# A change to a kernel

A Trainium2 kernel in raw Bass. Each change is traced through the code before it is run; then its result is given, and at the end why.

## The inputs

From the reference program:

~~~python
D_MODEL = 1024
BATCH = 1
SEQ = 1024
DEPTH = 1
DEC_BATCH = 8
DEC_SEQ = 8
PAST_LEN = 256
PAGE_SIZE = 128
A_PATTERNS = ((128, 1), (512, 4), (2048, 16))
A_GROUPS = 3
A_HEADS = 4
A_HEAD_DIM = 128
A_GROUP_WIDTH = A_HEADS * A_HEAD_DIM
A_WIDTH = A_HEADS * A_HEAD_DIM
B_HEADS = 8
B_KEY_DIM = D_MODEL // B_HEADS
B_VAL_DIM = D_MODEL // B_HEADS
B_KEY_WIDTH = B_HEADS * B_KEY_DIM
B_WIDTH = B_HEADS * B_VAL_DIM
B_CHUNK = 64
C_WINDOWS = (2, 4, 8, 16)
C_GROUPS = 4
C_GROUP_DIM = 128
C_WIDTH = C_GROUPS * C_GROUP_DIM
C_HIST = 15
N_BRANCH = 3
EPS = 1e-6
NEG = -1e30
IN_SPLITS = (A_GROUPS * A_GROUP_WIDTH, A_GROUPS * A_GROUP_WIDTH, A_GROUPS * A_GROUP_WIDTH, A_WIDTH,
             B_KEY_WIDTH, B_KEY_WIDTH, B_WIDTH, B_WIDTH, C_WIDTH, C_WIDTH, N_BRANCH * D_MODEL)
IN_WIDTH = 13312
F32 = jnp.float32
kernel_name = 'hybrid_dilated_hgrn2_pool_decode_step'
_drawn_inputs = setup_inputs
def setup_inputs(seed: int = 0) -> dict:
    key = jax.random.key(seed)
    ks = jax.random.split(key, 24)
    def nrm(k, shape, scale):
        return jax.random.normal(k, shape, F32) * scale
    inp = {}
    inp['x_prompt'] = nrm(ks[0], (BATCH, SEQ, D_MODEL), 1.0)
    inp['x_sample'] = nrm(ks[1], (DEC_BATCH, DEC_SEQ, D_MODEL), 1.0)
    for i, (win, _) in enumerate(A_PATTERNS):
        inp['cache_kv_w%d' % win] = nrm(ks[2 + i], (DEPTH, DEC_BATCH, min(win, PAST_LEN), 2, A_HEADS, A_HEAD_DIM), 1.0)
    inp['state_hgrn'] = nrm(ks[5], (DEPTH, DEC_BATCH, B_HEADS, B_KEY_DIM, B_VAL_DIM), 0.5)
    inp['state_pool'] = nrm(ks[6], (DEPTH, DEC_BATCH, C_HIST, C_WIDTH), 1.0)
    inp['norm_pre'] = 1.0 + nrm(ks[7], (DEPTH, D_MODEL), 0.02)
    inp['norm_post'] = 1.0 + nrm(ks[8], (DEPTH, D_MODEL), 0.02)
    inp['w_in'] = nrm(ks[9], (DEPTH, D_MODEL, IN_WIDTH), D_MODEL ** -0.5)
    inp['hgrn_lb_logits'] = nrm(ks[10], (DEPTH, B_KEY_WIDTH), 0.5)
    inp['hgrn_norm'] = 1.0 + nrm(ks[11], (DEPTH, B_VAL_DIM), 0.02)
    inp['pool_w'] = nrm(ks[12], (DEPTH, C_GROUPS, C_GROUP_DIM, C_GROUP_DIM), C_GROUP_DIM ** -0.5)
    inp['pool_scale'] = 1.0 + nrm(ks[13], (DEPTH, C_WIDTH), 0.1)
    inp['w_br_a'] = nrm(ks[14], (DEPTH, A_WIDTH, D_MODEL), A_WIDTH ** -0.5)
    inp['w_br_b'] = nrm(ks[15], (DEPTH, B_WIDTH, D_MODEL), B_WIDTH ** -0.5)
    inp['w_br_c'] = nrm(ks[16], (DEPTH, C_WIDTH, D_MODEL), C_WIDTH ** -0.5)
    inp['w_out'] = nrm(ks[17], (DEPTH, D_MODEL, D_MODEL), D_MODEL ** -0.5)
    return inp
def setup_inputs(seed=0):
    import zlib
    import numpy as np
    out = dict(_drawn_inputs(seed))
    spreads = {}
    factors = {}
    for name, (base, spread) in spreads.items():
        noise = np.random.default_rng([zlib.crc32(name.encode()), seed]).standard_normal(out[name].shape)
        drawn = base * np.exp(spread * noise) if base else spread * noise
        out[name] = __import__('jax').numpy.asarray(drawn.astype(out[name].dtype))
    for name, factor in factors.items():
        out[name] = (out[name] * factor).astype(out[name].dtype)
    return out
~~~

## The kernel

This version passes the check below. Parts that the changes do not touch are left out, as marked.

~~~python
import concourse.bass as bass
from concourse import mybir
from contextlib import ExitStack
F32 = mybir.dt.float32
F32R = mybir.dt.float32r
I32 = mybir.dt.int32
ALU = mybir.AluOpType
ACT = mybir.ActivationFunctionType
AX = mybir.AxisListType
D = 1024
P = 128
KO = D // P
# ... lines 13 to 15 left out
NT = SEQ + NS
# ... lines 17 to 20 left out
AH, BH, CG, AG = 4, 8, 4, 3
GROUP = AH * P
HIST = 15
WINDOWS = (2, 4, 8, 16)
COL_AQ, COL_AK, COL_AV, COL_AG = 0, 3 * GROUP, 6 * GROUP, 9 * GROUP
COL_BQ = COL_AG + GROUP
COL_BF, COL_BI, COL_BG = COL_BQ + D, COL_BQ + 2 * D, COL_BQ + 3 * D
COL_CU = COL_BG + D
COL_CG = COL_CU + GROUP
COL_MG = COL_CG + GROUP
CHUNKS = ((0, 384), (384, 384), (768, NT - 768))
NCH = len(CHUNKS)
SLOTS = 2
Y_A, Y_C = BH, BH + AH
# ... lines 35 to 74 left out
def build(nc, A, OUT):
    ctx = ExitStack()
    with ctx:
        def sb(name, shape, dt=F32, scope=ctx):
            return scope.enter_context(nc.sbuf_tensor(name, list(shape), dt))
        def sem(name, scope):
            h = lot[0].enter_context(nc.semaphore(name))
            taken.append(h.num)
            return h
        lot, taken = [ExitStack()], []
        def fresh_semaphores():
# ... lines 86 to 97 left out
            lot[0].close()
            lot[0] = ExitStack()
# ... lines 100 to 106 stand in the diff
        psum = ctx.enter_context(nc.psum_tensor("psum", [P, 8, 512], F32))
        ident = sb("ident", (P, P))
# ... lines 109 to 123 left out
        def col(w, at):
            return w[:, :, bass.ds(at, P)]
        def nc_sem(name):
            return ctx.enter_context(nc.semaphore(name))
        class Conveyor:
# ... lines 129 to 132 left out
            def __init__(self, tag, scope, misc_banks, units):
# ... lines 134 to 140 left out
                self.held_sp = sem(f"{tag}_held_sp", scope)
# ... lines 142 to 144 left out
            def load(self, sp, u, s, src):
                sp.wait_ge(self.split_done, u + (self.u0 + 1))
                sp.sem_inc(self.held_sp, 1)
# ... lines 148 to 157 left out
            def project(self, pe, u, s, c, nko, hi, lo, each=None, half=None):
                t0, n = CHUNKS[c]
                if each is None:
# ... lines 161 to 164 left out
                if half is not None:
# ... lines 166 to 171 left out
                for step in steps:
                    w, x, k = step
                    if w is w_hi and each is not None:
                        pe.wait_ge(each[0 if x is hi else 1], k + 1)
                    if w is w_lo and k == 0 and c == 0:
                        pe.wait_ge(self.split_done, u + (1 + SLOTS + self.u0))
                    mm = pe.matmul(psum[:, c, 0:n], w[:, s, k, :], x[:, k, t0:t0 + n],
                                   start=step is first, stop=step is last)
# ... lines 180 to 183 left out
            def empty(self, act, u, c, dst, func, raw=None):
                t0, n = CHUNKS[c]
                self.projected(act, u, c)
                if raw is not None:
                    act.activation(raw[:, t0:t0 + n], psum[:, c, 0:n], ACT.Copy)
                act.activation(dst[:, t0:t0 + n], psum[:, c, 0:n], func).then_inc(self.bank_free, 1)
            def emptied(self, eng, u, c=NCH - 1):
                eng.wait_ge(self.bank_free, u * NCH + (c + 1 + NCH + NCH * self.u0))
# ... lines 192 to 228 left out
        def empty_ext(cv, act, u, c, x):
# ... lines 230 to 233 left out
            else:
                act.activation(x[:, HIST + t0:EXT], psum[:, c, 0:SEQ - t0], ACT.Copy)
                act.activation(samples(x)[:, :, HIST:SEXT],
# ... lines 237 to 243 stand in the diff
            scope = ExitStack()
            with scope:
# ... lines 246 to 282 left out
                raw = [w_raw, flat[2][:, 0:2 * D].rearrange("p (s k m) -> p s k m", s=2, k=KO)]
# ... lines 284 to 296 left out
                copied = sem("g_bank_copied", scope)
                summed = sem("g_bank_summed", scope)
# ... lines 299 to 305 stand in the diff
                def quarter(x, a, b):
                    return x[:, a * HK:(a + 1) * HK, b * HN:(b + 1) * HN]
# ... lines 308 to 315 left out
                def place(n, r):
                    return 7 * n + ORDER.index(r)
# ... lines 318 to 324 left out
                def block_of(n, u, half):
                    return raw[n % 2][:, u, half * HK:(half + 1) * HK, :]
# ... lines 327 to 332 left out
                def by_class(n, x, t0, end):
                    step = (1, 4, 8)[ROWS[(n - GATE_PAIRS) // 2][1]] if n >= GATE_PAIRS else 1
                    return x[:, 0:SEQ].rearrange("p (r m) -> p r m", r=step)[:, :, t0 // step:end // step]
                def in_order(n, x, w):
                    step = (1, 4, 8)[ROWS[(n - GATE_PAIRS) // 2][1]] if n >= GATE_PAIRS else 1
# ... lines 338 to 360 left out
                with nc.Block() as block:
                    @block.sync
                    def _(sp):
# ... lines 364 to 373 left out
                        for dst, src in ((band[:, :], A["c_band"]), (pair[:, :], A["c_pair"]),
                                         (h_norm[:, :], A["hgrn_norm"].rearrange("a p -> p a")),
                                         (p_scale[:, :], A["pool_scale"][0].rearrange("(g p) -> p g", p=P))):
                            sp.dma_start(dst, src, allow_slow_non_contiguous=True).then_inc(const_in, 16)
# ... lines 378 to 380 left out
                        for n in range(PAIRS):
# ... lines 382 to 385 left out
                            if n < GATE_PAIRS:
                                at = COL_MG + (D + 4 * P + 2 * P * n if n < 2 else
                                               2 * P * (n - 2) if n < 6 else 2 * D + 2 * P * (n - 6))
                            else:
                                at = ROWS[(n - GATE_PAIRS) // 2][0] + (n - GATE_PAIRS) % 2 * 2 * P
                            for u in range(2):
                                sp.dma_start(raw[n % 2][:, u, :, :], col(w_in, at + u * P)).then_inc(raw_in[n % 2], 16)
                        weights_ready(sp, 7 * (PAIRS - 1) - 1)
# ... lines 394 to 397 left out
                    def _(pool):
# ... lines 399 to 401 left out
                        for n in range(1, PAIRS):
# ... lines 403 to 410 left out
                        for s in range(SLOTS):
                            pool.wait_ge(done, 14 * PAIRS - 4 + 4 * s)
                            cv.split(pool, SLOTS + s, s, 1, KO)
                    @block.tensor
                    def _(pe):
# ... lines 416 to 437 left out
                        for n in range(PAIRS):
                            for r in ORDER:
                                m = place(n, r)
                                hi, lo, ready = moving(r)
                                if n == 0 and r == 0:
                                    cv.emptied(pe, 1)
                                for j in range(2):
# ... lines 445 to 458 left out
                                    if n == 0 and ready is not None and j == 0:
# ... lines 460 to 464 left out
                                    for at, (w, x, k) in enumerate(steps):
                                        if w is w_lo and k == 0 and j == 0:
                                            weights_ready(pe, m)
                                        if n == 0 and ready is not None and x is lo and k == 0 and j == 0:
# ... lines 469 to 473 left out
                        for c in range(NCH):
                            if c == NCH - 1:
                                pe.wait_ge(copied, 8 * PAIRS)
                            cv.project(pe, SLOTS, 0, c, KO, x_hi, x_lo)
                    @block.scalar
                    def _(act):
# ... lines 480 to 504 left out
                        def copy(dst, n, r, j, func=ACT.Copy):
                            product_done(act, n, r, j)
                            return act.activation(dst, bank(n, r, j), func).then_inc(copied, 1)
# ... lines 508 to 517 left out
                        act.activation(q0[:, 0:t0], q0[:, 0:t0], ACT.Sigmoid).then_inc(closed, 1)
# ... lines 519 to 523 left out
                        act.dma_start(gates_d[0], q0[:, :]).then_inc(first_out, 16)
# ... lines 525 to 532 left out
                        act.dma_start(gates_d[1], q0[:, :]).then_inc(first_out, 16)
# ... lines 534 to 543 left out
                        for n in range(PAIRS):
# ... lines 545 to 550 left out
                            if n < GATE_PAIRS:
                                act.activation(outs[0], outs[0], ACT.Sigmoid).then_inc(closed, 1)
                                act.wait_ge(closed, 2 * n + 2)
                            act.dma_start(gates_d[2 * n + 2], outs[0]).then_inc(out[0], 16)
                            act.wait_ge(summed, 6 * n + 6)
                            if n < GATE_PAIRS:
                                act.activation(outs[1][:, HN:NT], outs[1][:, HN:NT], ACT.Sigmoid).then_inc(closed, 1)
# ... lines 558 to 566 left out
                            act.dma_start(gates_d[2 * n + 3], outs[1]).then_inc(out[1], 16)
# ... lines 568 to 572 left out
                        for r in range(2):
                            act.wait_ge(out[r], 16 * PAIRS)
                    @block.vector
                    def _(dve):
# ... lines 577 to 599 left out
                        def differ(name, dst, x, y, needs):
                            dve.wait_ge(t_full, FULLS[needs])
                            dve.tensor_tensor(dst, x, y, ALU.subtract).then_inc(t_full, 1)
# ... lines 603 to 690 left out
        def prefetch(sp, dsts, srcs, done):
            for dst, src in zip(dsts, srcs):
                sp.dma_start(dst[:, :], src).then_inc(done, 16)
        def final_phase(bufs, gt):
            U_B, U_AC = SLOTS, SLOTS + KO
            UNITS = SLOTS + 3 * KO
            G_B, G_A, G_C = -2, 6, 14
            scope = ExitStack()
            with scope:
# ... lines 700 to 766 left out
                with nc.Block() as block:
                    @block.sync
                    def _(sp):
                        def weights(u):
                            t = (u - U_AC) // 2
                            src = col(w_br["b"], (u - U_B) * P) if u < U_AC else col(w_br["ac"[u % 2]], t * P)
                            cv.load(sp, u, u % 2, src)
# ... lines 774 to 783 left out
                        for t in range(KO):
# ... lines 785 to 791 left out
                            sp.dma_start(gt[t % 2][:, :], gates_d[at]).then_inc(gate_in[t % 2], 16)
# ... lines 793 to 796 left out
                        for t in range(KO):
# ... lines 798 to 807 left out
                            if t == LAST:
                                for s in range(SLOTS):
                                    sp.wait_ge(cv.split_done, UNITS - SLOTS + s + (cv.u0 + 1 + SLOTS))
                                    first_weights(s, 0)
                            sp.wait_ge(a_used, t + 1)
                            if t < LAST:
                                sp.dma_start(gt[0][:, :], gates_d[G_A + t + 1]).then_inc(gate_in[0], 16)
# ... lines 815 to 817 left out
                            if t < LAST:
                                sp.dma_start(mt[:, :], merged_d[t + 1]).then_inc(rows_in, 16)
                                sp.wait_ge(c_used, t + 1)
                                sp.dma_start(gt[1][:, :], gates_d[G_C + t + 1]).then_inc(gate_in[1], 16)
# ... lines 822 to 1072 left out
        def hgrn_phase(ext, p_gate, p_graw, then):
            tag = "b"
            UNITS = 4
            POOL_AT = (COL_CU, COL_CG, COL_CU + P, COL_CU + 2 * P)
            scope = ExitStack()
            with scope:
# ... lines 1079 to 1087 left out
                gate = sb("b_gate", (P, NT), F32, scope)
# ... lines 1089 to 1112 left out
                gate_ready = sem("b_gate_ready", scope)
# ... lines 1114 to 1117 left out
                y_out = sem("b_y_out", scope)
# ... lines 1119 to 1122 left out
                M, MISC = {}, 0
# ... lines 1124 to 1128 left out
                HP = P // 2
# ... lines 1130 to 1141 left out
                with nc.Block() as block:
                    @block.sync
                    def _(sp):
                        for dst, src in ((level[:, :, :], A["c_level"]), (own_row[:, :], A["c_own_row"]),
                                         (own_col[:, :, :], A["c_own_col"])):
                            sp.dma_start(dst, src).then_inc(const_in, 16)
# ... lines 1148 to 1161 left out
                    def _(act):
                        act.sem_inc(stored, 32)
                        act.sem_inc(y_ready, 1)
                        act.sem_inc(y_out, 16)
# ... lines 1166 to 1179 left out
                        def store_y(i):
                            act.wait_ge(y_ready, i + 2)
                            act.dma_start(y_d[bass.ds(i, 1)].rearrange("o p t -> p (o t)"), gate[:, :])\
                                .then_inc(y_out, 16)
# ... lines 1184 to 1188 left out
                        with act.Fori(0, BH - 1) as i:
# ... lines 1190 to 1201 left out
                            act.wait_ge(gate_ready, i + 1)
# ... lines 1203 to 1218 left out
                        act.wait_ge(y_out, 16 * BH + 16)
                    @block.tensor
                    def _(pe):
# ... lines 1222 to 1326 left out
                        for c in range(NCH - 1):
                            cv.project(pe, BH * UNITS + len(POOL_AT), 0, c, KO, x_hi, x_lo)
                    @block.vector
                    def _(dve):
# ... lines 1331 to 1335 left out
                        with dve.Fori(0, BH) as i:
                            ch.loop(i * CHAIN, CHAIN)
                            u, m0 = i * UNITS, i * MISC
                            def take(n):
                                if n > 0:
                                    cv.copied(dve, m0, M[f"p{n}"] - 1)
                                for m, (b0, nb, w) in enumerate(level_uses(n)):
# ... lines 1343 to 1360 left out
                                    for r in range(0, w, HP):
                                        dst = halves(att[r:r + HP, b0:b0 + nb, r:r + HP])
                                        msk = halves(level[r:r + HP, n:n + 1, r:r + HP]).broadcast_to([HP, nb, nx, hf])
                                        src = bank[r:r + HP, 0:nb * HP // 2].rearrange("p (a x m) -> p a x m", a=nb, m=hf)
                                        ins = dve.copy_predicated(dst, msk, src)
# ... lines 1366 to 1386 left out
                            def rows_to(dst, m):
                                for q, (b0, nb) in enumerate(spans):
                                    bank = cv.filled(dve, m0, m + q)
                                    w = P if q < 2 else NS
                                    dve.tensor_copy(dst[0:w, b0:b0 + nb, :], bank[0:w, 0:nb * P]
                                                    .rearrange("p (a b) -> p a b", b=P)).then_inc(cv.misc_free, 1)
                            cv.emptied(dve, u)
                            ch.link(dve.tensor_scalar(ff[:, :], f_new[:, :], one_lb[:, bass.ds(i, 1)],
                                                      lb[:, bass.ds(i, 1)], ALU.mult, ALU.add))
# ... lines 1396 to 1411 left out
                            cv.emptied(dve, u + 3)
                            dve.wait_ge(y_out, i * 16 + 16)
                            dve.tensor_tensor(gate[:, :], g_new[:, :], g_raw[:, :], ALU.mult)\
                                .then_inc(gate_ready, 1)
# ... lines 1416 to 1419 left out
                            for t in range(TILES):
                                if t % 4 == 0:
                                    bank = cv.filled(dve, m0, M["ds"] + t // 4)
# ... lines 1423 to 1430 left out
                                if t == 3:
                                    ins.then_inc(cv.misc_free, 1)
                                    cv.copied(dve, m0, M["ds"])
# ... lines 1434 to 1437 left out
                            cv.copied(dve, m0, M["ds"] + 1)
# ... lines 1439 to 1463 left out
                            dve.wait_ge(gate_ready, i + 1)
                            for q, (b0, nb) in enumerate(spans):
# ... lines 1466 to 1468 left out
                                dve.scalar_tensor_tensor(out=gate[:, ts], in0=bank[:, 0:n], scalar=h_norm[:, :],
                                                         in1=gate[:, ts], op0=ALU.mult, op1=ALU.mult)\
                                    .then_inc(cv.misc_free, 1)
                            cv.copied(dve, m0, M["y"] + 2)
# ... lines 1473 to 1479 stand in the diff
            with scope:
                cv = Conveyor("a", scope, (3, 4, 7), AH * UNITS)
# ... lines 1482 to 1484 left out
                gate = sb("a_gate", (P, NT), F32, scope)
                graw = sb("a_gate_raw", (P, NT), F32, scope)
                T_COLS = [[P] + [2 * P] * 7, [P, 2 * P] * 4, [P] * 8]
                T_AT, at = [], 0
                for g in range(AG):
                    row = []
                    for w in T_COLS[g]:
                        row.append(at)
                        at += w
                    T_AT.append(row)
# ... lines 1495 to 1505 left out
                yt = graw
# ... lines 1507 to 1512 left out
                kh = sb("s_k", (P, AG, NS), F32, scope)
# ... lines 1514 to 1549 left out
                y_out = sem("a_y_out", scope)
                chain = sem("a_chain", scope)
                CHAIN = 23
                spans = ((0, 4), (4, 4), (8, 1))
                COLS = [COL_AQ, COL_AK, COL_AQ + GROUP, COL_AK + GROUP, COL_AQ + 2 * GROUP,
# ... lines 1555 to 1564 stand in the diff
                M_P = [37] + [40 + n for n in range(8)]
                V_OUT = 16 * 6
# ... lines 1567 to 1585 left out
                def load_rows(sp, dst, b, which, hd, done):
                    c = [x[b, :, which, hd, :] for x in caches]
                    sp.dma_start(dst[:, 0:1, :], c[0].rearrange("(n p) o e -> p n (o e)", p=P)).then_inc(done, 16)
                    sp.dma_start(dst[:, 1:3, :], c[1].rearrange("(n p) o e -> p n (o e)", p=P)).then_inc(done, 16)
                    sp.dma_start(dst[:, 3, :], c[2].rearrange("(a r) o e -> a r (o e)", r=16)[:, 0:8, :])\
                        .then_inc(done, 16)
                with nc.Block() as block:
                    @block.sync
                    def _(sp):
                        sp.dma_start(mask[:, :], A["c_sample_mask"]).then_inc(mask_in, 16)
                        sp.dma_start(fold[:, :], A["c_fold"]).then_inc(mask_in, 16)
                        def head(h, after):
                            hd = bass.ds(h, 1)
# ... lines 1599 to 1613 stand in the diff
                            sp.wait_ge(krow_ready, h * 6 + 1)
                            sp.sem_inc(cv.held_sp, 1)
                            row(5)
                            weights(7)
                            sp.wait_ge(s_o_done, h + 1)
                            sp.sem_inc(cv.held_sp, 1)
                            keys_in(0)
                            keys_in(1)
                            sp.wait_ge(scores_max, h * AG + 2)
# ... lines 1623 to 1631 stand in the diff
                            d = stat_d[hd]
                            sp.dma_start(d[:, :, 0, :].rearrange("o (n i r) s -> i (o r) n s", n=2, r=4),
# ... lines 1634 to 1638 left out
                            sp.sem_inc(cv.held_sp, 1)
# ... lines 1640 to 1642 left out
                            sp.sem_inc(cv.held_sp, 1)
# ... lines 1644 to 1646 left out
                            sp.sem_inc(cv.held_sp, 1)
# ... lines 1648 to 1652 left out
                            sp.sem_inc(cv.held_sp, 1)
                            cv.copied(sp, h * MISC, M_V[0] + 2)
                            sp.sem_inc(cv.held_sp, 1)
                            for g in range(AG):
                                if g == 2:
                                    cv.copied(sp, h * MISC, M_V[1] + 2)
                                    sp.sem_inc(cv.held_sp, 1)
                                sp.dma_start(spread_w[g], d[g:g + 1, :].broadcast_to([P, SEQ])).then_inc(weights_in[g], 16)
                            cv.load(sp, h * UNITS + (UNITS + 1), 1, after[1])
                        with sp.Fori(0, AH - 1) as h:
                            head(h, [col(w_in, h * P + (P + COLS[j])) for j in range(SLOTS)])
                        head(AH - 1, then)
                    @block.gpsimd
                    def _(pool):
                        with pool.Fori(0, AH) as h:
                            for j in range(UNITS):
                                cv.split(pool, h * UNITS + (SLOTS + j), j % 2, h * (UNITS // 2) + (1 + j // 2), KO)
                    @block.tensor
                    def _(pe):
                        pe.sem_inc(s_o_done, 1)
                        for h in range(AH):
                            u, m0 = h * UNITS, h * MISC
                            def chunk(j, c):
                                cv.project(pe, u + AT[j], AT[j] % 2, c, KO, x_hi, x_lo)
                            def next_head(c):
                                cv.project(pe, u + UNITS, 0, c, KO, x_hi, x_lo)
                            def ready(j):
                                if j in FROM_ROWS:
                                    pe.wait_ge(row_in[j], h * 16 + 16)
                                else:
                                    cv.emptied(pe, u + AT[j])
                            def unit(j):
                                for c in range(NCH):
                                    chunk(j, c)
                            def scores(g):
                                ready(U_Q[g])
                                ready(U_K[g])
                                for n in range(4):
                                    bank = cv.fill(pe, m0, M_S[g] + n)
                                    for c in (2 * n, 2 * n + 1):
                                        w = T_COLS[g][c]
                                        a = (c % 2) * 2 * P
                                        mm = pe.matmul(bank[:, a:a + w], tokens(DST[U_Q[g]], c),
                                                       keys(DST[U_K[g]], g, c), start=True, stop=True)
# ... lines 1697 to 1707 left out
                            def k_rows(g):
                                src, sample = DST[U_K[g]], kh[:, g, :]
# ... lines 1710 to 1720 left out
                            def v_rows(g):
                                ready(U_V[g])
                                src = DST[U_V[g]]
                                rows(src, M_V[g], src[:, SEQ:NT])
# ... lines 1725 to 1735 stand in the diff
                                b = ORDER[i]
                                pe.wait_ge(k_in[b], h * 48 + 48)
# ... lines 1738 to 1741 left out
                            def key_scores(i):
# ... lines 1743 to 1751 left out
                                                       skip_group_check=True)
# ... lines 1753 to 1764 stand in the diff
                            v_rows(0)
                            chunk(8, 0)
# ... lines 1767 to 1769 left out
                            chunk(8, 1)
# ... lines 1771 to 1774 left out
                                               start=True, stop=True)
# ... lines 1776 to 1782 stand in the diff
                                mm = pe.transpose(bank[:, n * NS:(n + 1) * NS], sprob[:, n * P:(n + 1) * P],
# ... lines 1784 to 1837 left out
                                                           stop=(c == TILES - 1), skip_group_check=True)
                                return mm
# ... lines 1840 to 1846 stand in the diff
                                values(n - 1)
                            values(N_PT - 1).then_inc(o_done, 1)
                            next_head(1)
                            next_head(2)
                    @block.scalar
                    def _(act):
                        act.sem_inc(y_ready, 1)
                        act.sem_inc(y_out, 16)
                        act.sem_inc(krow_out, 32)
                        act.sem_inc(vrow_out, V_OUT)
                        def head(h, more):
                            u = h * UNITS
                            def diagonal(x):
                                return bass.AP(x.tensor, x.offset, [list(x.ap[0]), [QB + TB, 4], [1, TB]])
                            def chunk(j, c):
                                g = U_Q.index(j) if j in U_Q else U_K.index(j) if j in U_K else U_V.index(j)
                                t0, n = CHUNKS[c]
                                end = min(t0 + n, SEQ)
                                cv.projected(act, u + AT[j], c)
                                ins = act.activation(by_class(DST[j][:, 0:SEQ], g)[:, :, t0 // STEP[g]:end // STEP[g]],
                                                     psum[:, c, 0:end - t0].rearrange("p (m r) -> p r m", r=STEP[g]),
                                                     ACT.Copy)
                                if c == NCH - 1:
                                    new = psum[:, c, SEQ - t0:n]
                                    if j in U_Q:
                                        own_queries(g, new)
                                    ins = act.activation(qh[:, g, :] if j in U_Q else kh[:, g, :] if j in U_K else
                                                         DST[j][:, SEQ:NT], new, ACT.Copy)
                                ins.then_inc(cv.bank_free, 1)
# ... lines 1876 to 1881 left out
                            def sample_of(j):
                                act.wait_ge(row_in[j], h * 16 + 16)
                                new = DST[j][:, SEQ:NT]
                                if j in U_Q:
                                    g = U_Q.index(j)
                                    own_queries(g, new)
                                    return act.activation(qh[:, g, :], new, ACT.Copy)
                                return act.activation(kh[:, U_K.index(j), :], new, ACT.Copy)
                            def unit(j):
                                for c in range(NCH):
                                    chunk(j, c)
# ... lines 1893 to 1900 left out
                            def rows_out(g, which, src, done):
                                o = OUT[("kv128_p", "kv512_p", "kv2048_p")[g]]
                                hd = bass.ds(h, 1)
# ... lines 1904 to 1912 left out
                                act.dma_start(o[0, :, :, which, hd, :].rearrange("b t o e -> (b t) (o e)"),
                                              src[0:NS, TILES, :]).then_inc(done, 16)
# ... lines 1915 to 1921 stand in the diff
                            sample_of(4)
                            sample_of(5).then_inc(sample_ready, 1)
                            exps(1)
# ... lines 1925 to 1932 stand in the diff
                            act.wait_ge(spread, h + 1)
                            act.activation(ex[:, :, :], ex[:, :, :], ACT.Exp).then_inc(group_exp, 1)
                            unit(8)
                            act.wait_ge(krow_ready, h * 6 + 4)
                            rows_out(0, 1, vrow[0], vrow_out)
                            act.wait_ge(s_negmax, h + 1)
# ... lines 1939 to 1946 stand in the diff
                            rows_out(2, 1, vrow[2], vrow_out)
                            if more:
                                cv.empty(act, u + UNITS, 0, q0, ACT.Copy)
                            act.wait_ge(y_ready, h + 2)
                            act.dma_start(y_d[bass.ds(h + Y_A, 1), :, :].rearrange("o p t -> p (o t)"), yt[:, :])\
                                .then_inc(y_out, 16)
                            if more:
                                cv.empty(act, u + UNITS, 1, q0, ACT.Copy)
                        with act.Fori(0, AH - 1) as h:
                            head(h, True)
                        head(AH - 1, False)
                        act.wait_ge(y_out, 16 * AH + 16)
                        act.wait_ge(krow_out, 96 * AH + 32)
                        act.wait_ge(vrow_out, V_OUT * AH + V_OUT)
                    @block.vector
                    def _(dve):
# ... lines 1963 to 1967 left out
                        with dve.Fori(0, AH) as h:
                            ch.loop(h * CHAIN, CHAIN)
                            u, m0 = h * UNITS, h * MISC
# ... lines 1971 to 1998 left out
                            def rows(dst, m):
                                for q, (b0, nb) in enumerate(spans):
                                    bank = cv.filled(dve, m0, m + q)
                                    w = P if q < 2 else NS
                                    dve.tensor_copy(dst[0:w, b0:b0 + nb, :], bank[0:w, 0:nb * P]
# ... lines 2004 to 2080 left out
                                                [:, :, 0:TB], bank[:, n * NS:(n + 1) * NS]
                                                .rearrange("p (b t) -> p b t", t=TB))
# ... lines 2083 to 2089 stand in the diff
                                if n in (0, 4, 7):
                                    dve.wait_ge(weights_in[BLOCKS[n][0][0]], h * 16 + 16)
# ... lines 2092 to 2095 left out
                                if n == 0:
# ... lines 2097 to 2099 left out
                                    dve.tensor_tensor(yt[:, SEQ:NT], bank[:, 0:NS], gate[:, SEQ:NT], ALU.mult)\
# ... lines 2101 to 2103 left out
                            dve.tensor_tensor(yt[:, 0:SEQ], psum[:, 5:7, :].rearrange("p a b -> p (a b)"),
                                              gate[:, 0:SEQ], ALU.mult).then_inc(y_ready, 1)
                            ch.end(AH)
        def pool_phase(ext, gate, graw, ahead, then):
            scope = ExitStack()
            with scope:
                cv = Conveyor("c", scope, (3, 4, 5, 6), 4)
                hist = sb("c_hist", (NB * HIST, GROUP), F32, scope)
                acc = [sb(f"c_sum{i}", (P, EXT + NB * SEXT), F32, scope) for i in range(2)]
                pooled = sb("c_pooled", (P, NT), F32, scope)
                gates = [(gate, graw), (sb("c_gate1", (P, NT), F32, scope), sb("c_gate_raw1", (P, NT), F32, scope))]
# ... lines 2115 to 2117 left out
                last_p = sb("c_last_p", (HIST, GROUP), F32, scope)
                last_s = sb("c_last_s", (NB * HIST, GROUP), F32, scope)
# ... lines 2120 to 2126 left out
                y_out = sem("c_y_out", scope)
# ... lines 2128 to 2130 left out
                MISC = 5
# ... lines 2132 to 2134 left out
                def y_of(g):
                    return yt if g < CG - 1 else graw
                with nc.Block() as block:
                    @block.sync
                    def _(sp):
# ... lines 2140 to 2145 left out
                        cv.copied(sp, (CG - 1) * MISC, 4)
# ... lines 2147 to 2156 left out
                    def _(pe):
                        def mix(g):
                            pe.wait_ge(pooled_ready, g + 1)
                            for q, (t0, n) in enumerate(cols):
                                bank = cv.fill(pe, g * MISC, 1 + q)
                                pe.matmul(bank[:, 0:n], pw[:, g, :], pooled[:, t0:t0 + n], start=True, stop=True)\
                                    .then_inc(cv.misc_done, 1)
                        def last_rows(g):
                            bank = cv.fill(pe, g * MISC, 4)
# ... lines 2166 to 2168 left out
                        def history(g):
                            bank = cv.fill(pe, g * MISC, 0)
# ... lines 2171 to 2185 left out
                    def _(act):
                        def gate_of(g):
                            if g > 1:
                                act.wait_ge(y_ready, g - 1)
                            for c in range(NCH):
                                cv.empty(act, U_GATE[g], c, gates[g % 2][0], ACT.Sigmoid, raw=gates[g % 2][1])
                        def store_y(g):
                            act.wait_ge(y_ready, g + 1)
                            act.dma_start(y_d[Y_C + g], y_of(g)[:, :]).then_inc(y_out if g < CG - 1 else pool_y_out, 16)
# ... lines 2195 to 2203 left out
                        for c in range(NCH - 1):
                            cv.empty(act, CG, c, gate, ACT.Sigmoid)
                        store_y(3)
                        act.wait_ge(y_out, 16 * (CG - 1))
                    @block.vector
                    def _(dve):
# ... lines 2210 to 2214 left out
                        for g, win in enumerate(WINDOWS):
                            x = ext[g % 3]
                            bank = cv.filled(dve, g * MISC, 0)
# ... lines 2218 to 2222 left out
                            cv.copied(dve, g * MISC, 0)
                            if g == 3:
                                cv.emptied(dve, U_CU3)
# ... lines 2226 to 2229 left out
                            while w < win:
                                dst = acc[n % 2]
                                ch.link(dve.tensor_tensor(dst[:, 2 * w - 1:end], src[:, 2 * w - 1:end],
                                                          src[:, w - 1:end - w], ALU.add))
                                src, w, n = dst, 2 * w, n + 1
# ... lines 2235 to 2246 left out
                            if g > 0:
                                cv.emptied(dve, U_GATE[g])
                            sg, raw = gates[g % 2]
                            ch.link(dve.tensor_tensor(sg[:, :], sg[:, :], raw[:, :], ALU.mult))
                            if 0 < g < CG - 1:
                                dve.wait_ge(y_out, 16 * g)
# ... lines 2253 to 2270 left out
        with ExitStack() as kept:
            ext = [sb(f"c_ext{i}", (P, EXT + NB * SEXT), F32, kept) for i in range(3)]
            gate = sb("c_gate", (P, NT), F32, kept)
            graw = sb("c_gate_raw", (P, NT), F32, kept)
# ... lines 2275 to 2292 left out
def kernel(**inputs):
# ... lines 2294 to 2302 left out
    for name, a in constants(np).items():
        arrays["const_" + name] = a
        ins["c_" + name] = nc.dram_tensor("const_" + name, a.shape, mybir.dt.from_np(a.dtype),
                                          kind="ExternalInput").ap()
# ... lines 2307 to 2311 left out
~~~

## The check

Each version is built for the chip and then run in the instruction-level simulator with its race detector on. The run must end, and the outputs must be finite and agree with the reference within bounds. A version can fail by a data race, a semaphore race, a deadlock, NaN or inf, wrong values, a read of memory that it has not written, or a refusal by the build. The simulator fills memory that was never written with NaN and refuses most reads of bytes that still belong to an earlier tile. The race detector takes semaphore waits and drains, with what follows from them, as order. Queue order serves between TensorE's matmuls and transposes, except in the row-tile case below; on another engine it does not order a compute instruction's write after an earlier compute instruction's read, whatever the distance. It also counts as data races, when nothing orders them, two engines on one PSUM bank and 32-partition quadrant, reads included; two matmuls from different row tiles of one tiling mode into one bank and quadrant; and two Pool instructions in which different Q7 cores both read or both write the same 16 partitions, the cores being counted from each operand's start partition. A wait on an engine's compute instruction covers its earlier compute instructions. Most reads of SBUF or PSUM bytes last written under another tensor's name are refused, padding included.

## Change 1, to the kernel above

~~~diff
--- before.py
+++ after.py
@@ -100,7 +100,7 @@
             taken.clear()
         merged_d = nc.dram_tensor("merged_rows", (KO, P, NT), F32, kind="Internal").ap()
         y_d = nc.dram_tensor("branch_outputs", (2 * KO, P, NT), F32, kind="Internal").ap()
-        gates_d = nc.dram_tensor("gate_rows", (38, P, NT), F32, kind="Internal").ap()
+        gates_d = nc.dram_tensor("gate_rows", (46, P, NT), F32, kind="Internal").ap()
         stat_d = nc.dram_tensor("stat_rows", (AH, SEQ, 2, 2), F32, kind="Internal").ap()
         weight_d = nc.dram_tensor("group_weights", (AH, AG, SEQ), F32, kind="Internal").ap()
         pool_y_out = ctx.enter_context(nc.semaphore("pool_y_out"))
@@ -237,7 +237,7 @@
                                psum[:, c, SEQ - t0:n].rearrange("p (b t) -> p b t", t=TB),
                                ACT.Copy).then_inc(cv.bank_free, 1)
         def norm_and_gate_phase(first, then, q0):
-            GATE_PAIRS, PAIRS = 10, 18
+            GATE_PAIRS, PAIRS = 10, 22
             HK, HN, N = KO // 2, NT // 2, NT // 4
             ORDER = (0, 3, 1, 2, 5, 4, 6)
             SHIFT = 7 * PAIRS - 4
@@ -299,7 +299,7 @@
                 closed = sem("g_gates_closed", scope)
                 out = [sem(f"g_out{r}", scope) for r in range(2)]
                 first_out = sem("g_first_out", scope)
-                ROWS = ((COL_AQ + GROUP, 1), (COL_AQ + 2 * GROUP, 2), (COL_AK + 2 * GROUP, 2), (COL_AV, 0),)
+                ROWS = ((COL_AQ + GROUP, 1), (COL_AK + GROUP, 1), (COL_AQ + 2 * GROUP, 2), (COL_AK + 2 * GROUP, 2), (COL_AV, 0), (COL_AG, 0),)
                 FULLS = {"x12": 1, "x11": 2, "t1": 3, "x22": 4, "t2": 5, "t3": 6, "x21": 7, "t4": 8}
                 def rows(t):
                     return P if t < TILES else NS
@@ -1473,7 +1473,7 @@
                             dve.sem_inc(y_ready, 1)
                             ch.end(BH)
         def attention_phase(then, q0):
-            UNITS, MISC = 6, 48
+            UNITS, MISC = 4, 48
             KB = 4
             KW = KB * P + AG * NS
             scope = ExitStack()
@@ -1555,10 +1555,11 @@
                         COL_AK + 2 * GROUP, COL_AV, COL_AV + GROUP, COL_AV + 2 * GROUP, COL_AG]
                 DST = [qk[0], qk[1], qk[2], qk[3], qk[0], qk[1], qk[2], qk[3], qk[0], gate]
                 U_Q, U_K, U_V, U_G = (0, 2, 4), (1, 3, 5), (6, 7, 8), 9
-                FROM_ROWS = (2, 4, 5, 6)
+                FROM_ROWS = (2, 3, 4, 5, 6, 9)
                 HERE = [j for j in range(len(COLS)) if j not in FROM_ROWS]
                 AT = {j: n for n, j in enumerate(HERE)}
                 sample_ready = sem("a_sample_ready", scope)
+                gate_ready = sem("a_gate_ready", scope)
                 row_in = {j: sem(f"a_row_in{j}", scope) for j in FROM_ROWS}
                 M_S, M_K, M_V = (0, 5, 11), (4, 9, 15), (24, 30, 34)
                 M_KT, M_NEW, M_SPT, M_O, M_BACK = [18 + n for n in range(6)] + [27, 28], 29, 33, 38, 39
@@ -1599,15 +1600,16 @@
                             def keys_in(half):
                                 for b in range(4 * half, 4 * half + 4):
                                     load_rows(sp, kv[b], b, 0, hd, k_in[b])
-                            def row(j):
-                                sp.dma_start(DST[j][:, :], gates_d[bass.ds(h + (22 + AH * FROM_ROWS.index(j)), 1), :, :]
+                            def row(j, dst=None):
+                                dst = DST[j] if dst is None else dst
+                                sp.dma_start(dst[:, :], gates_d[bass.ds(h + (22 + AH * FROM_ROWS.index(j)), 1), :, :]
                                              .rearrange("o p t -> p (o t)")).then_inc(row_in[j], 16)
                             def weights(j):
                                 cv.load(sp, h * UNITS + AT[j], AT[j] % 2, col(w_in, h * P + COLS[j]))
                             sp.wait_ge(y_ready, h + 1)
                             sp.sem_inc(cv.held_sp, 1)
                             row(2)
-                            weights(3)
+                            row(3)
                             sp.wait_ge(scores_max, h * AG + 1)
                             sp.sem_inc(cv.held_sp, 1)
                             row(4)
@@ -1623,9 +1625,11 @@
                             sp.sem_inc(cv.held_sp, 1)
                             row(6)
                             weights(8)
+                            sp.wait_ge(y_out, h * 16 + 16)
+                            sp.sem_inc(cv.held_sp, 1)
+                            row(9, graw)
                             for b in range(4):
                                 load_rows(sp, kv[VC[b]], b, 1, hd, v_in[b])
-                            weights(9)
                             cv.load(sp, h * UNITS + UNITS, 0, after[0])
                             sp.wait_ge(exp_done, h * AG + AG)
                             sp.sem_inc(cv.held_sp, 1)
@@ -1725,11 +1729,12 @@
                             unit(1)
                             scores(0)
                             k_rows(0)
-                            unit(3)
+                            chunk(7, 0)
+                            pe.wait_ge(sample_ready, 2 * h + 1)
                             scores(1)
                             k_rows(1)
-                            chunk(7, 0)
-                            pe.wait_ge(sample_ready, h + 1)
+                            chunk(7, 1)
+                            pe.wait_ge(sample_ready, 2 * h + 2)
                             scores(2)
                             k_rows(2)
                             def keys_t(i):
@@ -1753,12 +1758,11 @@
                                 return mm
                             keys_t(0)
                             keys_t(1)
-                            chunk(7, 1)
+                            chunk(7, 2)
                             pe.wait_ge(y_ready, h + 1)
                             key_scores(0)
                             keys_t(2)
                             keys_t(3)
-                            chunk(7, 2)
                             key_scores(2).then_inc(keys_used, 1)
                             keys_t(4)
                             keys_t(5)
@@ -1776,7 +1780,7 @@
                             mm.then_inc(cv.misc_done, 1)
                             chunk(8, 2)
                             v_rows(1)
-                            unit(9)
+                            next_head(0)
                             pe.wait_ge(s_prob_ready, h + 1)
                             bank = cv.fill(pe, m0, M_SPT, True)
                             for n in range(KB):
@@ -1840,7 +1844,6 @@
                             pe.wait_ge(exp_done, h * AG + AG)
                             turn(0)
                             sample_values()
-                            next_head(0)
                             sample_back()
                             for n in range(1, N_PT):
                                 turn(n)
@@ -1915,7 +1918,7 @@
                             chunk(0, 2)
                             unit(1)
                             sample_of(2)
-                            unit(3)
+                            sample_of(3).then_inc(sample_ready, 1)
                             exps(0)
                             act.wait_ge(krow_ready, h * 6 + 1)
                             rows_out(0, 0, krow, krow_out)
@@ -1925,8 +1928,8 @@
                             act.wait_ge(krow_ready, h * 6 + 2)
                             rows_out(1, 0, krow, krow_out)
                             chunk(7, 0)
+                            chunk(7, 1)
                             exps(2)
-                            chunk(7, 1)
                             chunk(7, 2)
                             act.wait_ge(krow_ready, h * 6 + 3)
                             rows_out(2, 0, krow, krow_out)
@@ -1939,8 +1942,8 @@
                             act.activation(sprob[:, :], sprob[:, :], ACT.Exp, bias=snm[:, :], scale=SCALE,
                                            accum_out=ssm[:, :]).then_inc(s_exp_done, 1)
                             act.wait_ge(y_out, h * 16 + 16)
-                            for c in range(NCH):
-                                cv.empty(act, u + AT[U_G], c, gate, ACT.Sigmoid, raw=graw)
+                            act.wait_ge(row_in[U_G], h * 16 + 16)
+                            act.activation(gate[:, :], graw[:, :], ACT.Sigmoid).then_inc(gate_ready, 1)
                             act.wait_ge(krow_ready, h * 6 + 5)
                             rows_out(1, 1, vrow[1], vrow_out)
                             act.wait_ge(krow_ready, h * 6 + 6)
@@ -2083,7 +2086,7 @@
                             dve.tensor_copy(spt[:, :, :], bank[0:NS, KB * NS:(KB + AG) * NS]
                                             .rearrange("p (a b) -> p a b", b=NS)).then_inc(cv.misc_free, 1)
                             rows(vrow[2], M_V[2])
-                            cv.emptied(dve, u + AT[U_G])
+                            dve.wait_ge(gate_ready, h + 1)
                             ch.link(dve.tensor_tensor(gate[:, :], gate[:, :], graw[:, :], ALU.mult))
                             for n in range(N_PT):
                                 nb = len(BLOCKS[n])
~~~

### Trace

**1. The diff in order.**
- `gates_d` goes from 38 to 46 rows.
- `PAIRS` goes from 18 to 22.
- `ROWS` gains AK+GROUP (class 1) and AG (class 0).
- Attention `UNITS` goes from 6 to 4.
- `FROM_ROWS` gains 3 and 9; semaphore `gate_ready` and two more `row_in` are added.
- `row(j, dst)`: `row(3)` replaces `weights(3)`, and `row(9, graw)` after a `y_out` wait replaces `weights(9)`.
- PE: `unit(3)` and `unit(9)` go, the `chunk(7,*)` calls move up, `sample_ready` counts by two, and `next_head(0)` moves up.
- ACT: `sample_of(3)` replaces `unit(3)`, `chunk(7,1)` goes before `exps(2)`, and one Sigmoid from `graw` replaces three `cv.empty`.
- DVE waits on `gate_ready` instead of the unit's banks.

**2. Do writer and reader agree on rows of `gates_d`?** Pair n writes rows 2n+2 and 2n+3. n=10 gives 22, 23 and n=21 gives 44, 45. The reader takes `22 + AH * FROM_ROWS.index(j)` plus h. Indices 0 to 5 for j = 2, 3, 4, 5, 6, 9 give bases 22, 26, 30, 34, 38, 42, and the last is 45, inside 46. The `ROWS` order AQ+G, AK+G, AQ+2G, AK+2G, AV, AG matches j = 2, 3, 4, 5, 6, 9. Each row of `ROWS` spans two pairs of 2·128 columns, which is four heads. The final phase uses offsets 6 and 14 plus t, all below 22. Indices close.

**3. Is the order of tokens right?** `by_class` takes steps (1,4,8). AK+GROUP carries class 1, the class of AQ+GROUP, whose row already fed `scores(1)`. AG carries class 0, so tokens stay in order, as the gate multiply needs. Sigmoid in the gate phase is limited to `n < GATE_PAIRS`, so row 9 holds raw values and ACT applies Sigmoid later. No double activation.

**4. Does 22 disturb rings in the gate phase?** `raw[n % 2]` ends on the same parity. Product numbers grow by 28 places, 56 half-products, a multiple of 4 and 8. A ring of eight banks keeps its phase; a ring of six would not. `bank(n, r, j)` is left out, as are the uses of `SHIFT`. The printed counts, `8 * PAIRS`, `14 * PAIRS - 4` and `16 * PAIRS`, all scale. The printed lines show no break; the unseen bank map stays a residual risk for `pe.wait_ge(copied, 8 * PAIRS)` before chunk 2.

**5. Unit numbering.** `HERE` = [0, 1, 7, 8], so `AT` = {0:0, 1:1, 7:2, 8:3}. Slots are 0, 1, 0, 1. Pool splits for h=0 are units 2, 3, 4, 5 in slots 0, 1, 0, 1 with round counts 1, 1, 2, 2; for h=1 units 6 to 9 with 3, 3, 4, 4. Loads on SP are 7 (unit 2), 8 (unit 3), then `h * UNITS + UNITS` (unit 4) and unit 5. PE projects 0, 1, 7, 8, next in that order, and ACT empties in that order: `chunk(7,0..2)`, `unit(8)`, then next c=0. Monotone counts hold. The conveyor total is 16, still even.

**6. Can `chunk(7,0)` before `scores(1)` deadlock?** It needs `weights(7)`, which SP issues after `krow_ready >= h*6+1`. That follows `k_rows(0)`, which PE issues before `chunk(7,0)`. Bank 0 was emptied by ACT's `unit(1)`. SP's earlier wait is `scores_max >= h*AG+1`, from `scores(0)`. No cycle. `chunk(7,1)` on PE stands before `scores(2)`, and ACT's `chunk(7,1)` before `exps(2)`, so ACT never waits for a product behind the scores it must serve. `chunk(7,2)` follows `keys_t(1)`, whose data come from `keys_in` before SP's `scores_max` wait for 2; `scores(1)` does not need them.

**7. `qk[3]`: row 3, then unit 7.** SP's `row(3)` stands behind `y_ready >= h+1`, which DVE raises after the last PE product of the previous head, so `v_rows(1)` has read the old bytes. PE's `ready(3)` waits for `row_in[3]` at h*16+16. Overwriting by ACT's `chunk(7,0)` comes after `exps(1)` and `krow_ready >= h*6+2`, thus after `scores(1)` and `k_rows(1)`.

Does ACT's read in `sample_of(3)` precede ACT's write of `DST[7][:, SEQ:NT]` in the detector's sense? Queue order is not enough. The read increments `sample_ready`, PE waits for 2h+1 before `k_rows(1)`, DVE copies it, and ACT waits `krow_ready`. That chain orders the pair.

**8. `kh` and `qh` for group 1.** They used to be covered by the emptied wait of unit 3. Now `sample_of(2)` then `sample_of(3).then_inc(sample_ready, 1)` covers both, and PE waits 2h+1 before `scores(1)`. `sample_of(5)` brings 2h+2, waited before `scores(2)`. For h=3 the values are 7 and 8. Both increments are by ACT in order, so no different increment can meet a wait. SP's `row(6)` into `qk[2]` waits `scores_max` 2, which follows the same chain past `sample_of(2)`'s read.

**9. `graw`, which is also `yt`.** Could `row(9, graw)` overwrite the y of the previous head while it is stored? SP waits `y_out >= h*16+16`; the start gives 16, and head h-1's store brings h*16+16. That store follows `y_ready`, so DVE's writes to `yt` and its reads of `graw` and `gate` have finished. ACT waits `row_in[U_G]` at h*16+16 and then writes `gate`. DVE waits `gate_ready >= h+1` before multiplying, so through ACT it is after the DMA too. DVE's later writes to `yt` come after ACT's read by the same wait. Full width NT is loaded, samples included, so no unwritten column is read. Whether another name shares `graw` early in a head is in left-out lines; the print shows only `yt = graw`.

**10. Removed waits.** `cv.emptied(dve, u + AT[U_G])` also implied ACT had passed units 7 and 8; `gate_ready` is raised later in the same ACT queue, after `unit(8)`. PE's `unit(9)` implied that unit 8's banks were emptied; `v_rows(2)` itself calls `ready(8)`, which waits for it.

**11. `next_head(0)` earlier.** It uses slot 0 weights, loaded by SP before its `exp_done` wait, split after `chunk(7,2)`. Bank 0 must be free of `chunk(8,0)`; ACT's `unit(8)` stands behind `spread`, which `unit(9)` at the same place relied on. ACT empties it into `q0` after `krow_ready` 6, past the `v_rows(2)` reads of `qk[0]`. Printed work in between uses misc banks 3, 4, 7 and output banks 5, 6, so bank 0 may stay full. Some of the sample lines are left out.

**12. Legality.** The Trainium skill's ScalarE page lets an ACTIVATE read and write SBUF operands; [128, NT] fp32 is within its free size. Three more semaphores are small against the 256 on the core, of which some are reserved. No SBUF tensor was added.

**13. Weighing.** No printed line shows a fault. The riskiest new access is the DMA into `graw`, closed by `sp.wait_ge(y_out, h * 16 + 16)`, with `row_in[U_G]` and `gate_ready` behind it. What remains is the unseen ring in the gate phase and possible aliases. The forecast is that the version will pass.

Verdict before the run: it passes the check (chance of passing: 79 in 100).

### Result

The version passed the check. It also gave the right result on a Trainium2 chip.

## Why change 1 passed

A near version failed with a data race:

~~~text
RaceCondition: Single-core race (core 0)
READ(s_k) without proper synchronization with prior op WRITE(s_k) which is Activation instruction #312, but this READ is only synchronized with Activation instructions through #308.
Prior Instruction I-10283 : ACT Activation wait:S[a_row_in3]>=R[Activation_tmp_10275] out=[dt.float32@s_k_set+64:[[192, 128], [1, 64]]] in=[dt.float32@a_feature3_set+1024:[[1088, 128], [1, 64]], 0, 1, 0] func=ActivationFunctionType.Copy 
[cut]
~~~

From that version to this one:

~~~diff
--- before.py
+++ after.py
@@ -1731,8 +1731,9 @@
                             k_rows(0)
                             chunk(7, 0)
+                            pe.wait_ge(sample_ready, 2 * h + 1)
                             scores(1)
                             k_rows(1)
                             chunk(7, 1)
-                            pe.wait_ge(sample_ready, h + 1)
+                            pe.wait_ge(sample_ready, 2 * h + 2)
                             scores(2)
                             k_rows(2)
@@ -1918,5 +1919,5 @@
                             unit(1)
                             sample_of(2)
-                            sample_of(3)
+                            sample_of(3).then_inc(sample_ready, 1)
                             exps(0)
                             act.wait_ge(krow_ready, h * 6 + 1)
~~~

The place most easily broken is group 1's sample keys. With `unit(3)`, ACT copied the sample columns into `kh` in its last chunk, which ended in `ins.then_inc(cv.bank_free, 1)`. PE's `ready(3)` then waited on `cv.emptied`, so it followed that copy. Once 3 joins `FROM_ROWS`, `ready(3)` waits only on `row_in[3]`. That wait orders the incoming DMA, not ACT's `sample_of(3)`, which itself starts after the same DMA and writes `kh[:, U_K.index(j), :]`.

The near version left `sample_of(3)` without an increment and waited `sample_ready` at `h + 1` only before `scores(2)`. Its message names the write: an Activation Copy waiting on `a_row_in3`, from `a_feature3`, into `s_k` at element offset 64 of a 192-element row, 64 elements wide, which is group 1's part of `kh`. The reader is cut from the message. It is likely PE's use of the sample keys in `k_rows(1)`, where `sample = kh[:, g, :]`.

This version increments at `sample_of(3)` and places `pe.wait_ge(sample_ready, 2 * h + 1)` before `scores(1)`. The later wait becomes `2 * h + 2`, since each head now gives two increments. The rule, from the check and the message, is that a reader on another engine than the writer needs order from waits and drains, with what follows from them, that reaches the writing instruction; a shared source semaphore is not such order.

The trace in hindsight. The forecast was right. Step 8 decided it: it named the `kh` and `qh` writes, the added increment and the wait at 2h+1, with 7 and 8 for the last head, and these recount. Step 13 nevertheless ranked the DMA into `graw` as riskiest; the near run shows `kh` was the tighter place.

In step 11 the comparison with `unit(9)` concerns bank 0, which its first chunk also took after `unit(8)`; the weight slots differ, 1 for `unit(9)` and 0 for `next_head(0)`, and the step treats slot 0 separately.

Step 4 rested on the left-out `bank` map, step 9 on unseen aliases of `graw`, step 11 on left-out sample lines. The pass settles these doubts for the check, and the correct chip run agrees.

To carry over. When a unit's result comes by DMA instead of from PSUM, list what the old bank-emptied wait also covered, such as a side copy by ScalarE. Check that each reader of that copy stands behind a wait that covers it, with counts rescaled for every added increment.
